# A change to a kernel

A Trainium2 kernel in raw Bass. Each change is traced through the code before it is run; then its result is given, and at the end why.

## The inputs

From the reference program:

~~~python
D_MODEL = 1024
BATCH = 1
SEQ = 256
DEPTH = 2
GRID_W = 64
CTX_LEN = 256
HEAD_DIM = 64
A_Q_HEADS = 8
A_KV_HEADS = 2
B_HEADS = 4
B_KEY_DIM = 128
B_VAL_DIM = 128
HGRN_CHUNK = 32
C_HEADS = 16
NA_ROWS = 8
NA_COLS = 16
D_FF = 2816
CONV_W = 3
ROPE_THETA = 10000.0
Q_BLOCK = 128
EPS = 1e-6
ATTN_SCALE = HEAD_DIM ** -0.5
HGRN_SCALE = B_KEY_DIM ** -0.5
N_EVEN = (DEPTH + 1) // 2
N_ODD = DEPTH // 2
A_Q_W = A_Q_HEADS * HEAD_DIM
A_KV_W = A_KV_HEADS * HEAD_DIM
B_K_W = B_HEADS * B_KEY_DIM
B_V_W = B_HEADS * B_VAL_DIM
EVEN_IN_W = A_Q_W + 2 * A_KV_W + 3 * B_K_W + 2 * B_V_W
EVEN_SPLITS = (A_Q_W, A_Q_W + A_KV_W, A_Q_W + 2 * A_KV_W, A_Q_W + 2 * A_KV_W + B_K_W,
               A_Q_W + 2 * A_KV_W + 2 * B_K_W, A_Q_W + 2 * A_KV_W + 3 * B_K_W,
               A_Q_W + 2 * A_KV_W + 3 * B_K_W + B_V_W)
EVEN_OUT_W = A_Q_W + B_V_W
C_W = C_HEADS * HEAD_DIM
MOBA_HEAD_DIM = 128
MOBA_HEADS = D_MODEL // (2 * MOBA_HEAD_DIM)
MOBA_BLOCK = 256
MOBA_TOPK = 3
GLA_DV = 128
def setup_inputs(seed=0):
    out = dict(first_inputs(seed))
    for name, value in second_inputs(seed + 1).items():
        if name != "x":
            out[name + "_2"] = value
    return out
def setup_inputs(seed=0):
    import zlib
    import numpy as np
    out = dict(_drawn_inputs(seed))
    spreads = {}
    factors = {'even_q_norm': 3.833,
     'even_k_norm': 3.525,
     'odd_rpb': 4.573,
     'ffn_conv_b': 2.834,
     'rpe_bias_2': 3.447,
     'ev_gk_b_2': 8.0,
     'ev_norm_2': 27.238,
     'od_a_log_2': 3.941,
     'od_norm_2': 31.352}
    for name, (base, spread) in spreads.items():
        noise = np.random.default_rng([zlib.crc32(name.encode()), seed]).standard_normal(out[name].shape)
        drawn = base * np.exp(spread * noise) if base else spread * noise
        out[name] = __import__('jax').numpy.asarray(drawn.astype(out[name].dtype))
    for name, factor in factors.items():
        out[name] = (out[name] * factor).astype(out[name].dtype)
    return out
~~~

## The kernel

This version passes the check below. Parts that the changes do not touch are left out, as marked.

~~~python
from contextlib import ExitStack
import numpy as np
import concourse.bass as bass
from concourse import mybir
F32 = mybir.dt.float32
ALU = mybir.AluOpType
ACT = mybir.ActivationFunctionType
AX = mybir.AxisListType.X
# ... lines 9 to 15 stand in the diff
COLS = {}
_n = 0
# ... lines 18 to 30 left out
class Queues:
    def __init__(self, nc, ctx):
        self.nc, self.ctx = nc, ctx
        self.q = {e: [] for e in "pvags"}
        self.sem = {e: ctx.enter_context(nc.semaphore("done_" + e)) for e in "pvag"}
# ... lines 36 to 41 stand in the diff
        return name
    def wait(self, e, toks):
        for t in toks:
            if t is None:
                continue
            if isinstance(t, list):
                self.wait(e, t)
                continue
            s, v = t
            if v == 0:
                continue
            if self.seen[e].get(s, 0) >= v:
                continue
            self.seen[e][s] = v
            self.q[e].append(lambda eng, s=self.sem[s], v=v: eng.wait_ge(s, v))
    def op(self, e, f, *w):
        self.wait(e, w)
# ... lines 59 to 68 stand in the diff
        self.n[sem] += 16
        self.q[e].append(lambda eng, s=self.sem[sem]: eng.dma_start(out, in_).then_inc(s, 16))
# ... lines 71 to 76 stand in the diff
        op, quiet = Q.op, Q.quiet
        def sb(name, shape):
            return ctx.enter_context(nc.sbuf_tensor(name, shape, F32))
        ring = sb("ring", [128, RING, SLOT])
        X = sb("X", [128, 4, 1024])
        HT = sb("HT", [128, 8, 512])
        arena = sb("arena", [128, ARENA])
        ident = sb("ident", [128, 128])
        ones = sb("ones", [128, 128])
# ... lines 86 to 91 stand in the diff
        free = [None] * 8
        bank_at = [0]
# ... lines 94 to 97 left out
        Q.new_sem("small")
        Q.new_sem("outs")
        top = [0]
        def carve(*shape):
            n = int(np.prod(shape))
            a = top[0]
            top[0] += n
            assert top[0] <= ARENA, top[0]
            v = arena[:, a:a + n]
            if len(shape) == 2:
                return v.rearrange("p (a b) -> p a b", b=shape[1])
            if len(shape) == 3:
                return v.rearrange("p (a b c) -> p a b c", b=shape[1], c=shape[2])
            return v
        st_top = [0]
        def cstat(n):
            a = st_top[0]
            st_top[0] += n
# ... lines 116 to 122 stand in the diff
            st_top[0] = 0
            for i in range(8):
                free[i] = None
        def load(dst, src, *w):
            return Q.dma("g", "small", dst, src, *w)
        jobs = [0]
        released = {}
        def weights(*parts):
# ... lines 131 to 137 stand in the diff
                tok = Q.dma("s", f"w{s}", dst(ring[:, s, :]), src)
            return i, ring[:, s, :], tok
# ... lines 140 to 143 left out
        def release(i):
            released[i] = Q.now("p")
        def bank(banks=range(8)):
            banks = list(banks)
            b = banks[bank_at[0] % len(banks)]
            bank_at[0] += 1
            return b
        def mm(o, l, r, start, stop, *w):
            quiet("p", lambda e: e.matmul(o, l, r, start=start, stop=stop), *w)
        def mmi(o, l, r, start, stop, *w):
            return op("p", lambda e: e.matmul(o, l, r, start=start, stop=stop), *w)
        def tr(o, i, *w):
            k = i.shape[0]
            return op("p", lambda e: e.transpose(o, i, ident[0:k, 0:k]), *w)
        def vtt(o, a, b, f, *w, e="v"):
            return op(e, lambda g: g.tensor_tensor(o, a, b, f), *w)
        def vts(o, a, s1, s2, f1, f2, *w, e="v"):
            if f2 is None:
                return op(e, lambda g: g.tensor_scalar(o, a, s1, None, f1), *w)
            return op(e, lambda g: g.tensor_scalar(o, a, s1, s2, f1, f2), *w)
        def stt(o, a, s, b, f1, f2, *w):
            return op("v", lambda g: g.scalar_tensor_tensor(out=o, in0=a, scalar=s, in1=b, op0=f1, op1=f2), *w)
        def red(o, a, f, *w):
            return op("v", lambda g: g.tensor_reduce(o, a, AX, f), *w)
        def recip(o, a, *w):
            return op("v", lambda g: g.reciprocal(o, a), *w)
        def vcopy(o, a, *w, e="v"):
            return op(e, lambda g: g.tensor_copy(o, a), *w)
        def act(o, a, f, *w, scale=1.0, bias=0.0, accum=None):
            if accum is None:
                return op("a", lambda g: g.activation(o, a, f, scale=scale, bias=bias), *w)
            return op("a", lambda g: g.activation(o, a, f, scale=scale, bias=bias, accum_out=accum), *w)
        def copy(e, o, a, *w):
            if e == "a":
                return act(o, a, ACT.Copy, *w)
            return vcopy(o, a, *w, e=e)
        def bc(ap, n, at):
            shape = list(ap.shape)
            return ap.unsqueeze(at).broadcast_to(shape[:at] + [n] + shape[at:])
        def col(name, i, n):
            return colp[:, COLS[name] + i:COLS[name] + i + n]
        def row(name, n, i=0):
            return rowp[:, ROWS[name] + i:ROWS[name] + i + n]
# ... lines 187 to 195 left out
        load(X[:, 0:2, :], xv)
        tI = load(X[:, 2:4, :], cv)
# ... lines 198 to 204 stand in the diff
            for j in range(12):
                i, wt, tw = wtile(src[:, 512 * j:512 * j + 512], 8, 512)
                for m in range(4):
                    o = bk[:, (j * 4 + m) * 2:(j * 4 + m) * 2 + 2]
                    for k in range(8):
                        f = mmi if k == 7 else mm
# ... lines 211 to 217 stand in the diff
            t = vtt(dg, bc(ident[:, :], 8, 1), bc(c, 128, 2), MUL, *w)
# ... lines 219 to 225 left out
        def transposed(tiles, norm, sc, sh):
# ... lines 227 to 234 left out
            for i, t in enumerate(tiles):
# ... lines 236 to 240 left out
                for h in range(2):
# ... lines 242 to 246 left out
                    for c in range(4):
                        k = 4 * h + c
                        o, a = HT[:, k, 128 * t:128 * t + 128], ps[b][:, 128 * c:128 * c + 128]
                        if h == 0:
                            z = vts(o, a, sc(t)[:, k:k + 1], sh(t)[:, k:k + 1], MUL, ADD, tt_)
                        else:
# ... lines 253 to 259 stand in the diff
                for k in range(kc):
                    f = mmi if k == kc - 1 else mm
                    tm = f(ps[b][:, 0:n], lhs(k, t), wt[:, k, c0:c0 + n], k == 0, k == kc - 1, tw, free[b])
                free[b] = evac(t, ps[b][:, 0:n], tm)
        def lin_col(wt, tw, c0, m, rhs, kc, ntok, evac, banks=range(8)):
# ... lines 265 to 272 left out
            def f(t, p, tok):
                flip[0] ^= 1
                return copy("va"[flip[0]], dst(t), p, tok)
            return f
        def evc(dst):
            def f(p, tok):
                flip[0] ^= 1
                return copy("va"[flip[0]], dst, p, tok)
            return f
        def attention(items, scale, nbuf=4):
            P = carve(nbuf, 512)
# ... lines 284 to 287 left out
            S = {}
# ... lines 289 to 355 left out
        def even_mixer():
            W, WO = A["even_w_in"][0], A["even_w_out"][0]
            G_ = carve(4, 512)
# ... lines 359 to 362 left out
            AA = carve(4, 768)
# ... lines 364 to 380 left out
            for dst, c in ((Z[0], 1280), (Z[1], 1792), (V, 2304), (G_, 2816)):
                i, wt, tw = wtile(W[:, c:c + 512], 8, 512)
                if dst is G_:
                    lin_tok(wt, tw, 0, 512, ht_tok, 8, range(4), lambda t, p, tok: act(G_[:, t, :], p, ACT.Silu, tok))
# ... lines 385 to 391 stand in the diff
            cs = carve(2, 64)
# ... lines 393 to 412 left out
            for t in range(4):
                b = bank()
                for h in range(4):
                    t_ = tr(ps[b][:, 128 * h:128 * h + 128], AA[:, t, 128 * h:128 * h + 128], Q.now("v"), free[b])
                free[b] = copy("v", QT[:, :, 128 * t:128 * t + 128], ps[b][:, :].rearrange("p (h c) -> p h c", c=128), t_)
# ... lines 418 to 424 stand in the diff
                B0 = 64 * kv
                for grp in range(2):
                    k0 = 0 if grp == 0 else 256
                    t0 = 2 * grp
                    items.append(dict(
                        q=lambda qt, B0=B0, pr=pr, t0=t0: QT[B0:B0 + 64, pr, 128 * (t0 + qt):128 * (t0 + qt) + 128],
                        k=KT[B0:B0 + 64, k0:512], nk=512 - k0, bias=None,
                        v=lambda kt, k0=k0, kv=kv: AA[:, k0 // 128 + kt, 640 + 64 * kv:704 + 64 * kv],
# ... lines 433 to 439 stand in the diff
            O = carve(4, 512)
# ... lines 441 to 444 left out
            S = carve(512)
# ... lines 446 to 448 left out
            for d in range(2):
# ... lines 450 to 470 left out
                for n, c in enumerate(order):
# ... lines 472 to 524 left out
                    if n < 3:
                        tkl = Q.now("p")
                    if d == 0:
# ... lines 528 to 534 stand in the diff
                tq = heads_rstd(O[:, t, :], 4, 128, 1.0 / 128, EPS, SQ[:, t, :], ss[:, 4 * t:4 * t + 4])
# ... lines 536 to 538 left out
                tq = vtt(O[:, t, :], O[:, t, :], G_[:, t, :], MUL, tq)
                b = bank()
# ... lines 541 to 547 stand in the diff
        def project_out(WO, OT, tiles):
            Y = Yh[0] = carve(4, 1024)
            for h in range(2):
                i, wt, tw = wtile(WO[:, 512 * h:512 * h + 512], 8, 512)
# ... lines 552 to 558 stand in the diff
            DG = carve(8, 128)
            SQ = carve(1024)
# ... lines 561 to 566 left out
            for t in tiles:
                act(SQ, Y[:, t, :], ACT.Square, Q.now("a"), accum=ss[:, t:t + 1])
            tq = rstd_of(ss[:, 0:len(tiles)], len(tiles), 1.0 / 1024, EPS, Q.now("a"))
# ... lines 570 to 576 stand in the diff
            WU, WD = A["ffn_w_up"][l], A["ffn_w_down"][l]
            HID = carve(22, NT)
            CB = carve(4, NT)
            cbf = [None] * 4
            for j in range(11):
# ... lines 582 to 588 left out
                for s in range(2):
# ... lines 590 to 606 left out
                    t = act(CB[:, rg, :], CB[:, rg, :], ACT.Silu, done[1])
# ... lines 608 to 614 stand in the diff
                bs = [4 * h + t for t in tiles]
                for q in range(3):
                    kc = (8, 8, 6)[q]
                    i, wt, tw = wtile(WD[1024 * q:1024 * q + 128 * kc, 512 * h:512 * h + 512], kc, 512)
                    for t in tiles:
                        for k in range(kc):
                            f = mmi if k == kc - 1 else mm
                            tm = f(ps[bs[t]][:, :], HID[:, 8 * q + k, 128 * t:128 * t + 128], wt[:, k, :],
                                   q == 0 and k == 0, q == 2 and k == kc - 1, tw)
# ... lines 624 to 630 stand in the diff
            W, WO = A["odd_w_qkv"][0], A["odd_w_out"][0]
# ... lines 632 to 640 left out
            for j in range(2):
# ... lines 642 to 644 left out
                release(i)
            for j in range(2):
# ... lines 647 to 659 stand in the diff
            gone = {}
            got = {}
# ... lines 662 to 676 left out
        def residual_ln(j, gname, bname, l):
# ... lines 678 to 684 left out
            for t in range(2):
# ... lines 686 to 689 left out
                a = vts(X[:, t, :], X[:, t, :], sm[:, 2 + t:3 + t], None, SUB, None, a)
                a = act(Y[:, t, :], X[:, t, :], ACT.Square, a, accum=ss[:, t:t + 1])
# ... lines 692 to 698 stand in the diff
            VM, GV, GG = carve(2, 512), carve(2, 512), carve(2, 512)
# ... lines 700 to 703 left out
            G = carve(2, 256)
# ... lines 705 to 724 left out
            lin_tok(wt, tw, 0, 512, ht_tok, 8, range(2), lambda t, p, tok: act(GG[:, t, :], p, ACT.Silu, tok))
            release(i)
# ... lines 727 to 733 stand in the diff
                tm = mmi(ps[b][:, 0:256], LR[0:16, 128 * t:128 * t + 128], W2[0:16, :], True, True, tw2)
                vtt(G[:, t, :], ps[b][:, 0:256], row("gkb", 256), ADD, tm)
            L_ = carve(2, 256)
            fl = lambda a: a.rearrange("p a b -> p (a b)")
            t = act(fl(L_), fl(G), ACT.Abs, Q.now("v"))
            t = act(fl(L_), fl(L_), ACT.Exp, t, scale=-1.0)
# ... lines 740 to 746 stand in the diff
            S = carve(2, 128)
            O = carve(2, 512)
# ... lines 749 to 800 left out
            readout(O, 4, GG, "evn", OT, 4, range(2))
            BI = carve(4, 512)
# ... lines 803 to 809 stand in the diff
            ss = cstat(nh * 2)
            SQ = carve(nh * 128)
            for t in tiles:
# ... lines 813 to 817 left out
                for q in range(nh // 4):
                    b = bank()
                    for h in range(4):
                        x0 = 512 * q + 128 * h
# ... lines 822 to 828 stand in the diff
            QC, KC, VC = QKV
            GATE = carve(2, 1024)
# ... lines 831 to 848 left out
            for j in range(2):
                i, wt, tw = wtile(W[:, 3072 + 512 * j:3584 + 512 * j], 8, 512)
                lin_tok(wt, tw, 0, 512, ht_tok, 8, range(2),
                        lambda t, p, tok, j=j: act(GATE[:, t, 512 * j:512 * j + 512], p, ACT.Silu, tok))
                release(i)
# ... lines 854 to 860 stand in the diff
            fl = lambda a: a.rearrange("p a b -> p (a b)")
# ... lines 862 to 885 left out
            SQ, RN = carve(512), carve(512)
            for D in (QC, KC):
                for j in range(4):
# ... lines 889 to 891 left out
                    tm = mmi(ps[b][:, :], ones[:, :], SQ, True, True, t)
                    t = vts(RN, ps[b][:, :], EPS, None, ADD, None, tm)
# ... lines 894 to 900 stand in the diff
                        b = bank()
# ... lines 902 to 908 stand in the diff
            E, T, U, W1, B_, ATT, KBG, VB, WV, KCT, QG, KEND, S = (carve(4, 128) for _ in range(13))
            scale = 128 ** -0.5
# ... lines 911 to 917 left out
            for gq in range(2):
                h0 = 4 * gq
                for t in range(2):
# ... lines 921 to 969 left out
                    for c in range(2):
# ... lines 971 to 984 left out
                        if t == 0 or c == 0:
# ... lines 986 to 990 left out
                            else:
                                for h in range(4):
# ... lines 993 to 1021 stand in the diff
                vts(gt, v, thr, None, ALU.is_gt, None)
                vts(eq, v, thr, None, ALU.is_equal, None)
                red(s[:, 0:1], gt, ADD)
                vts(s[:, 1:2], s[:, 0:1], -1.0, float(k), MUL, ADD)
# ... lines 1026 to 1070 stand in the diff
                    wt = half(g)(slot)
                    b = 2 * r + g
                    for m in range(2):
                        for k in range(8):
                            f = mmi if k == 7 else mm
                            tm = f(ps[b][:, 256 * m:256 * m + 256], wt[:, k, 128 * m:128 * m + 128], h2(k),
# ... lines 1077 to 1136 stand in the diff
            for half in range(2):
# ... lines 1138 to 1140 left out
                Q.wait("a", [t])
# ... lines 1142 to 1149 left out
        for l in range(2):
# ... lines 1151 to 1153 left out
            for half in range(2):
# ... lines 1155 to 1159 left out
                Q.wait("v", [Q.now("v")])
                Q.wait("a", [Q.now("v")])
# ... lines 1162 to 1176 left out
        Q.wait("s", [t])
# ... lines 1178 to 1195 left out
        def _(e):
# ... lines 1197 to 1204 stand in the diff
    c["rope"] = np.concatenate([np.cos(ang), np.sin(ang)], 1).astype(np.float32)
# ... lines 1206 to 1249 left out
        A[name] = I[name]
def kernel(**inputs):
    import concourse.bacc as _bacc
    from concourse.bass_utils import run_bass_kernel_spmd as _run
    I = {k: np.asarray(v) for k, v in inputs.items()}
    A = shape_constants()
# ... lines 1256 to 1276 left out
        A[name] = I[name]
# ... lines 1278 to 1281 left out
    for name, a in A.items():
        a = np.ascontiguousarray(a)
        arrays[f"in_{name}"] = a
        aps[name] = nc.dram_tensor(f"in_{name}", a.shape, mybir.dt.from_np(a.dtype), kind="ExternalInput").ap()
    if STAGE == 0:
        aps["cws"] = nc.dram_tensor("cws", [2, 64, 256], F32, kind="Internal").ap()
# ... lines 1288 to 1291 left out
~~~

## The check

Each version is built for the chip and then run in the instruction-level simulator with its race detector on. The run must end, and the outputs must be finite and agree with the reference within bounds. A version can fail by a data race, a semaphore race, a deadlock, NaN or inf, wrong values, a read of memory that it has not written, or a refusal by the build. The simulator fills memory that was never written with NaN and refuses most reads of bytes that still belong to an earlier tile.

## Change 1, to the kernel above

~~~diff
--- before.py
+++ after.py
@@ -9,7 +9,8 @@
 MUL, ADD, SUB, MAX, MIN = ALU.mult, ALU.add, ALU.subtract, ALU.max, ALU.min
 RING = 5
 SLOT = 4096
-ARENA = 22100
+ARENA = 22000
+CAP = 64
 EPS = 1e-6
 ALPHA = float(4 ** 0.25)
 NEXP = 64
@@ -36,6 +37,7 @@
         self.n = {e: 0 for e in "pvag"}
         self.seen = {e: {} for e in "pvags"}
         self.chained = "vag"
+        self.pe_count = 0
     def new_sem(self, name):
         self.sem[name] = self.ctx.enter_context(self.nc.semaphore(name))
         self.n[name] = 0
@@ -59,10 +61,12 @@
         if e in self.chained:
             self.wait(e, [(e, self.n[e])])
         self.n[e] += 1
+        self.pe_count += e == "p"
         self.q[e].append(lambda eng, s=self.sem[e]: f(eng).then_inc(s, 1))
         return (e, self.n[e])
     def quiet(self, e, f, *w):
         self.wait(e, w)
+        self.pe_count += e == "p"
         self.q[e].append(lambda eng: f(eng))
     def dma(self, e, sem, out, in_, *w):
         self.wait(e, w)
@@ -71,6 +75,28 @@
         return (sem, self.n[sem])
     def now(self, e):
         return (e, self.n[e])
+    def enter_if(self, flag, tok, name):
+        self.wait("s", [tok])
+        saved = (self.q, self.sem, self.n, self.seen)
+        self.q = {e: [] for e in "pvags"}
+        self.sem = {k: self.ctx.enter_context(self.nc.semaphore(f"{name}_{k}")) for k in self.sem}
+        self.n = {k: 0 for k in self.sem}
+        self.seen = {e: {} for e in "pvags"}
+        self.flag = flag
+        return saved
+    def wait_outer(self, e, saved, tok):
+        s, v = saved[1][tok[0]], tok[1]
+        self.q[e].append(lambda eng: eng.wait_ge(s, v))
+    def leave_if(self, saved):
+        body, flag = self.q, self.flag
+        self.q, self.sem, self.n, self.seen = saved
+        def run(eng, inner):
+            v = eng.value_load(flag, min_val=0, max_val=1 << 20)
+            with eng.If(v > 0):
+                for f in inner:
+                    f(eng)
+        for e in "pvags":
+            self.q[e].append(lambda eng, inner=body[e]: run(eng, inner))
 def program(nc, A, out):
     with ExitStack() as ctx:
         Q = Queues(nc, ctx)
@@ -86,6 +112,7 @@
         colp = sb("colp", [128, NCOL])
         rowp = sb("rowp", [128, NROW])
         mod = sb("mod", [128, 48, 2])
+        flag = ctx.enter_context(nc.sbuf_tensor("flag", [128, 2], mybir.dt.int32))
         csil = sb("csil", [128, 8, 4])
         st = sb("st", [128, 256])
         ps = [ctx.enter_context(nc.psum_tensor(f"ps{i}", [128, 512], F32)) for i in range(8)]
@@ -116,7 +143,8 @@
             assert st_top[0] <= 256
             return st[:, a:a + n]
         small_open = [None]
-        def fence():
+        def fence(name=""):
+            MARKS.append((name, Q.pe_count))
             toks = [Q.now(e) for e in "pvag"] + [Q.now("small")]
             for e in "pvag":
                 Q.wait(e, toks)
@@ -131,7 +159,7 @@
             i = jobs[0]
             jobs[0] += 1
             s = i % RING
-            if i >= RING:
+            if i - RING in released:
                 Q.wait("s", [released.pop(i - RING)])
             tok = None
             for dst, src in parts:
@@ -198,7 +226,9 @@
         op("v", lambda g: g.memset(ones[:, :], 1.0))
         for i, nm in enumerate(("c", "c_ctx", "c_2", "c_2")):
             act(csil[:, :, i], col(nm, 0, 8), ACT.Silu, tI)
-        fence()
+        fence("rstd_of")
+        def mod_of(l):
+            return mod
         def modulate(src, bname, l, which):
             b = bank()
             bk = ps[b]
@@ -211,7 +241,7 @@
                         t = f(o, wt[:, k, m * 128:m * 128 + 128], csil[:, k, which:which + 2], k == 0, k == 7, tw)
                 release(i)
             vtt(mod[:, :, :], bk[:, 0:96].rearrange("p (a b) -> p a b", b=2), bc(col(bname, 48 * l, 48), 2, 2), ADD, t)
-            fence()
+            fence("modulate")
         def scaled(dst, j, which, wname, l):
             return stt(dst, mod[:, 8 * j:8 * j + 8, which], 1.0, col(wname, 8 * l, 8), ADD, MUL)
         def spread(dst, c, dg, *w):
@@ -253,7 +283,7 @@
                             z = act(o, a, ACT.Identity, tt_, scale=sc(t)[:, k:k + 1], bias=sh(t)[:, k:k + 1])
                     free[b] = z
                 used[i % 2] = tt_
-            fence()
+            fence("transposed")
         def lin_tok(wt, tw, c0, n, lhs, kc, tiles, evac, banks=range(8)):
             for t in tiles:
                 b = bank(banks)
@@ -385,7 +415,7 @@
                 else:
                     lin_tok(wt, tw, 0, 512, ht_tok, 8, range(4), ev(lambda t, dst=dst: dst[:, t, :]))
                 release(i)
-            fence()
+            fence("e")
             OT = HT
             SQ = carve(640)
             ROT = carve(2, 320)
@@ -418,7 +448,7 @@
                 b = bank()
                 t_ = tr(ps[b][:, 0:128], AA[:, t, 512:640], free[b])
                 free[b] = copy("a", KT[:, 128 * t:128 * t + 128], ps[b][:, 0:128], t_)
-            fence()
+            fence("e")
             items = []
             for h in range(8):
                 kv, pr = h // 4, h % 4
@@ -433,7 +463,7 @@
                         nd=64, base=64 * (h % 2),
                         out=OT[64 * (h % 2):64 * (h % 2) + 64, h // 2, 256 * grp:256 * grp + 256]))
             attention(items, 0.125)
-            fence()
+            fence("e")
             top[0] = keep
             GG = carve(4, 512)
             KTT = carve(4, 512)
@@ -528,7 +558,7 @@
                         free[bo] = copy("v", O[:, c, :], ps[bo][:, :], Q.now("p"))
                     else:
                         free[bo] = vtt(O[:, c, :], O[:, c, :], ps[bo][:, :], ADD, Q.now("p"))
-                fence()
+                fence("e")
             ss = cstat(16)
             SQ = GG
             for t in range(4):
@@ -541,7 +571,7 @@
                 for h in range(4):
                     t_ = tr(ps[b][:, 128 * h:128 * h + 128], O[:, t, 128 * h:128 * h + 128], tq, free[b])
                 free[b] = copy("a", OT[:, 4:8, 128 * t:128 * t + 128], ps[b][:, :].rearrange("p (h c) -> p h c", c=128), t_)
-            fence()
+            fence("e")
             top[0] = 0
             project_out(WO, OT, range(4))
         Yh = [None]
@@ -552,7 +582,7 @@
                 lin_tok(wt, tw, 0, 512, lambda k, t: OT[:, k, 128 * t:128 * t + 128], 8, tiles,
                         ev(lambda t: Y[:, t, 512 * h:512 * h + 512]))
                 release(i)
-            fence()
+            fence("project_out")
         def residual_rms(j, wname, l, tiles):
             Y = Yh[0]
             R = carve(2, 1024)
@@ -570,7 +600,7 @@
             for t in tiles:
                 a = stt(Y[:, t, :], Y[:, t, :], ss[:, t:t + 1], R[:, t // 2, :], MUL, MUL, tq, tg)
                 vtt(X[:, t, :], X[:, t, :], Y[:, t, :], ADD, a)
-            fence()
+            fence("residual_rms")
         def conv_ffn(l, tiles):
             NT = 128 * len(tiles)
             ns = len(tiles) // 2
@@ -608,7 +638,7 @@
                     t = vtt(HID[:, m, :], CB[:, rg, :], CB[:, ra, :], MUL, t, done[0], e="g")
                     cbf[ra] = cbf[rg] = t
                 release(i)
-            fence()
+            fence("e")
             top[0] = 22 * NT
             Y = Yh[0] = carve(4, 1024)
             for h in range(2):
@@ -624,7 +654,7 @@
                         if q == 2:
                             copy("va"[t % 2], Y[:, t, 512 * h:512 * h + 512], ps[bs[t]][:, :], tm)
                     release(i)
-            fence()
+            fence("e")
             if len(tiles) == 4:
                 top[0] = 0
         def odd_mixer():
@@ -647,13 +677,13 @@
                 i, wt, tw = wtile(W[:, 2048 + 512 * j:2560 + 512 * j], 8, 512)
                 lin_tok(wt, tw, 0, 512, ht_tok, 8, range(4), ev(lambda t, j=j: V[:, t, 512 * j:512 * j + 512]))
                 release(i)
-            fence()
+            fence("odd_mixer")
             OT = HT
             attention(biased(BI, A["bias1"], 16, lambda h, qt: QT[64 * (h % 2):64 * (h % 2) + 64, h // 2, 128 * qt:128 * qt + 128],
                              lambda h: KT[64 * (h % 2):64 * (h % 2) + 64, h // 2, :], 512,
                              lambda h, kt: V[:, kt, 64 * h:64 * h + 64], 64,
                              lambda h: 64 * (h % 2), lambda h: OT[64 * (h % 2):64 * (h % 2) + 64, h // 2, 0:256]), 0.125)
-            fence()
+            fence("odd_mixer")
             top[0] = 0
             project_out(WO, OT, range(2))
         def biased(BI, src, nh, q, k, nk, v, nd, base, outf):
@@ -692,7 +722,7 @@
                 a = rstd_of(ss[:, t:t + 1], 1, 1.0 / 1024, 1e-5, a)
                 a = stt(X[:, t, :], X[:, t, :], ss[:, t:t + 1], R[:, 1, :], MUL, MUL, a, t2)
                 vtt(X[:, t, :], X[:, t, :], R[:, 2, :], ADD, a, t3)
-            fence()
+            fence("residual_ln")
         def moba_gla():
             W, WO = A["ev_w_in_2"][0], A["ev_w_out_2"][0]
             QM, KM = carve(4, 256), carve(4, 256)
@@ -727,7 +757,7 @@
             i, wt, tw = wtile(W[:, 3072:3088], 8, 16)
             lin_col(wt, tw, 0, 16, h2, 8, 256, lambda p, tok: vcopy(LR[0:16, :], p, tok))
             release(i)
-            fence()
+            fence("moba_gla")
             OT = HT
             for t in range(2):
                 b = bank()
@@ -740,7 +770,7 @@
             t = act(fl(L_), fl(L_), ACT.Ln, t, bias=1.0)
             t = stt(fl(G), fl(G), 0.0, fl(L_), MIN, SUB, t)
             tg = vts(fl(G), fl(G), 1.0 / 16, None, MUL, None, t)
-            fence()
+            fence("moba_gla")
             EB, EN, QE, KE = (carve(2, 128) for _ in range(4))
             KEND = carve(256)
             AT = carve(4, 64)
@@ -803,7 +833,7 @@
             attention(biased(BI, A["bias2"], 4, lambda h, qt: QM[:, h, 128 * qt:128 * qt + 128], lambda h: KM[:, h, :],
                              256, lambda h, kt: VM[:, kt, 128 * h:128 * h + 128], 128, lambda h: 0,
                              lambda h: OT[:, h, 0:256]), 128 ** -0.5)
-            fence()
+            fence("moba_gla")
             top[0] = 0
             project_out(WO, OT, range(2))
         def readout(O, nh, G, wname, OT, c0, tiles):
@@ -822,7 +852,7 @@
                         t_ = tr(ps[b][:, 128 * h:128 * h + 128], O[:, t, x0:x0 + 128], tq, free[b])
                     free[b] = copy("a", OT[:, c0 + 4 * q:c0 + 4 * q + 4, 128 * t:128 * t + 128],
                                    ps[b][:, :].rearrange("p (h c) -> p h c", c=128), t_)
-            fence()
+            fence("readout")
         def deltanet():
             W, WO = A["od_w_in_2"][0], A["od_w_out_2"][0]
             QKV = [carve(8, 256) for _ in range(3)]
@@ -854,7 +884,7 @@
             i, wt, tw = wtile(W[:, 4096:4112], 8, 16)
             lin_tok(wt, tw, 0, 16, ht_tok, 8, range(2), lambda t, p, tok: vcopy(BA[:, t, :], p, tok))
             release(i)
-            fence()
+            fence("e")
             VT = HT[:, 0:4, :].rearrange("p (t a) b -> p t (a b)", t=2)
             KT = HT[:, 4:8, :].rearrange("p (t a) b -> p t (a b)", t=2)
             O = VT
@@ -894,7 +924,7 @@
                     t = act(RN, RN, ACT.Ln, t)
                     t = act(RN, RN, ACT.Exp, t, scale=-0.5)
                     vtt(dv, dv, RN, MUL, t)
-            fence()
+            fence("e")
             for D, dst in ((KC, KT), (VC, VT)):
                 for t in range(2):
                     for q in range(2):
@@ -902,7 +932,7 @@
                         for h in range(4):
                             tm = tr(ps[b][:, 128 * h:128 * h + 128], D[:, 4 * q + h, 128 * t:128 * t + 128], free[b])
                         free[b] = copy("va"[q], dst[:, t, 512 * q:512 * q + 512], ps[b][:, :], tm)
-            fence()
+            fence("e")
             top[0] -= 1024
             vc = fl(VC)
             EGR, ET, AA, AAT = (vc[:, 512 * i:512 * i + 512].rearrange("p (h c) -> p h c", c=128) for i in range(4))
@@ -993,29 +1023,40 @@
                                     ts = stt(S[:, h, :], S[:, h, :], EGR[:, h, 64 * c + 63:64 * c + 64],
                                              ps[b][:, 128 * h:128 * h + 128], MUL, ADD, tm)
                             free[b] = ts
-            fence()
+            fence("each")
             OT = QC
             readout(O, 8, GATE, "odn", OT, 0, range(2))
             top[0] = 2048
             project_out(WO, OT, range(2))
             return
         def moe(l):
-            CWB = carve(NEXP, 256)
-            SG = carve(2, 512)
-            HI = carve(2, 512)
-            lo = top[0]
-            SC, SEL, MS, GT, EQ, CU = (carve(2, 64) for _ in range(6))
+            OVW = carve(2, 64)
+            base = top[0]
+            TRI, IOTA = carve(128), carve(64)
+            tc = load(TRI, A["cst"][:, 128:256])
+            tc = load(IOTA, A["cst"][:, 256:320])
+            XG = carve(2, 8, 512)
+            SEL = carve(2, 2, 512)
+            SEW = carve(2, 2, 512)
+            YB = carve(2, 1024)
+            SGT = carve(2, 256)
+            HID = carve(2, 256)
+            TT = carve(2, 512)
+            SG, HI = carve(512), carve(512)
+            SC, SL, MS, GT, EQ, CU, RK = (carve(2, 64) for _ in range(7))
             M8 = carve(2, 64)
             GS, GM, G8 = carve(2, 8), carve(2, 8), carve(2, 8)
             sv = cstat(16)
+            cscale = carve(8)
+            vts(cscale, mod_of(1)[:, 32:40, 0], 1.0, None, ADD, None)
+            cshift = mod_of(1)[:, 24:32, 0]
+            fl = lambda a: a.rearrange("p a b -> p (a b)")
+            h2 = lambda k: HT[:, k, 0:256]
             i, wt, tw = wtile(A["moe_router_w_2"][l], 8, 64)
             lin_tok(wt, tw, 0, 64, ht_tok, 8, range(2), lambda t, p, tok: act(SC[:, t, :], p, ACT.Exp, tok, scale=-1.0),
                     banks=(0, 1))
             release(i)
-            fl = lambda a: a.rearrange("p a b -> p (a b)")
-            t_ = vts(fl(SC), fl(SC), 1.0, None, ADD, None, Q.now("a"))
-            t_ = recip(fl(SC), fl(SC), t_)
-            vtt(SEL, SC, bc(row("rb", 64, 64 * l), 2, 1), ADD, t_)
+            tsc = Q.now("a")
             def choose(mask, v, k, v8, gt, eq, cu, s):
                 op("v", lambda g: g.max(v8, v))
                 thr = v8[:, k - 1:k]
@@ -1026,45 +1067,203 @@
                 op("v", lambda g: g.tensor_tensor_scan(cu, ones[:, 0:v.shape[1]], eq, 0.0, MUL, ADD))
                 stt(eq, cu, s[:, 1:2], eq, ALU.is_le, MUL)
                 return vtt(mask, gt, eq, ADD)
+            def shared():
+                half = lambda i: (lambda sl: sl[:, 2048 * i:2048 * i + 2048].rearrange("p (k n) -> p k n", n=256))
+                i, slot, tw = weights((half(0), A["sh_w_gate_2"][l].rearrange("(k p) n -> p k n", p=128)),
+                                      (half(1), A["sh_w_up_2"][l].rearrange("(k p) n -> p k n", p=128)))
+                tok = []
+                for g in range(2):
+                    wt = half(g)(slot)
+                    for m in range(2):
+                        for k in range(8):
+                            f = mmi if k == 7 else mm
+                            tm = f(ps[2 + g][:, 256 * m:256 * m + 256], wt[:, k, 128 * m:128 * m + 128], h2(k),
+                                   k == 0, k == 7, tw, free[2 + g])
+                    tok.append(tm)
+                release(i)
+                return tok
+            def shared_down(tok):
+                a = act(SG, ps[2][:, :], ACT.Silu, tok[0])
+                free[2] = a
+                t = free[3] = vtt(HI, SG, ps[3][:, :], MUL, a, tok[1])
+                i, slot, tw = weights((lambda sl: sl[:, 0:2048].rearrange("p (k n) -> p k n", n=1024),
+                                       A["sh_w_down_2"][l].rearrange("(k p) n -> p k n", p=128)))
+                wt = slot.rearrange("p (k n) -> p k n", n=1024)
+                hv = HI.rearrange("p (f t) -> p f t", t=256)
+                for tt_ in range(2):
+                    for h in range(2):
+                        for f in range(2):
+                            quiet("p", lambda e, o=ps[4 + 2 * tt_ + h][:, :], a=hv[:, f, 128 * tt_:128 * tt_ + 128],
+                                  b=wt[:, f, 512 * h:512 * h + 512], s=f == 0:
+                                  e.matmul(o, a, b, start=s, stop=False, skip_group_check=True), tw, t)
+                op("p", lambda e: e.matmul(ps[0][0:32, 0:32], ident[0:32, 0:32], ident[0:32, 0:32], start=True, stop=True),
+                   free[0])
+                release(i)
+            tok = shared()
+            t_ = vts(fl(SC), fl(SC), 1.0, None, ADD, None, tsc)
+            t_ = recip(fl(SC), fl(SC), t_)
+            vtt(SL, SC, bc(row("rb", 64, 64 * l), 2, 1), ADD, t_)
+            shared_down(tok)
             for t in range(2):
                 m8 = M8[:, t, :].rearrange("p (g k) -> p g k", k=8)
                 for g in range(8):
-                    op("v", lambda e, t=t, g=g, m8=m8: e.max(m8[:, g, :], SEL[:, t, 8 * g:8 * g + 8]))
+                    op("v", lambda e, t=t, g=g, m8=m8: e.max(m8[:, g, :], SL[:, t, 8 * g:8 * g + 8]))
                 vtt(GS[:, t, :], m8[:, :, 0], m8[:, :, 1], ADD)
                 choose(GM[:, t, :], GS[:, t, :], 4, G8[:, t, :], GT[:, t, 0:8], EQ[:, t, 0:8], CU[:, t, 0:8], sv[:, 0:2])
-                gb = bc(GM[:, t, :], 8, 2)
                 e8 = lambda a: a[:, t, :].rearrange("p (g k) -> p g k", k=8)
-                vtt(e8(MS), e8(SEL), gb, MUL)
+                vtt(e8(MS), e8(SL), bc(GM[:, t, :], 8, 2), MUL)
                 vts(GS[:, t, :], GM[:, t, :], -1.0, 1e30, ADD, MUL)
                 vtt(e8(MS), e8(MS), bc(GS[:, t, :], 8, 2), ADD)
-                choose(MS[:, t, :], MS[:, t, :], 6, G8[:, t, :], GT[:, t, :], EQ[:, t, :], CU[:, t, :], sv[:, 0:2])
-                vtt(MS[:, t, :], MS[:, t, :], SC[:, t, :], MUL)
+                tm_ = choose(SL[:, t, :], MS[:, t, :], 6, G8[:, t, :], GT[:, t, :], EQ[:, t, :], CU[:, t, :], sv[:, 0:2])
+                vtt(MS[:, t, :], SL[:, t, :], SC[:, t, :], MUL)
                 red(sv[:, 2:3], MS[:, t, :], ADD)
                 vts(sv[:, 2:3], sv[:, 2:3], 1e-20, None, ADD, None)
                 recip(sv[:, 3:4], sv[:, 2:3])
                 tq = vts(MS[:, t, :], MS[:, t, :], sv[:, 3:4], 2.5, MUL, MUL)
-            tw_ = tq
-            def route():
-                tm = tr(ps[2][0:64, 0:128], MS[:, 0, :], tw_)
-                tm = tr(ps[2][0:64, 128:256], MS[:, 1, :])
-                t = free[2] = vcopy(CTB[0:64, :], ps[2][0:64, 0:256], tm)
-                t = Q.dma("g", "small", A["cws"][l], CTB[0:64, :], t)
-                Q.wait("g", [t])
-                src = A["cws"][l:l + 1, :, :].rearrange("a e t -> a (e t)").broadcast_to([128, NEXP * 256])
-                return Q.dma("g", "small", fl(CWB), src)
+            a = mmi(ps[1][:, 0:64], TRI, SL[:, 0, :], True, True, tm_, tc, free[1])
+            mm(ps[1][:, 64:128], TRI, SL[:, 1, :], True, False)
+            a = mmi(ps[1][:, 64:128], ones[:, :], SL[:, 0, :], False, True)
+            a = stt(fl(RK), ps[1][:, 0:128], 1.0, fl(SL), ADD, MUL, a)
+            free[1] = a
+            a = vts(fl(RK), fl(RK), -1.0, None, ADD, None, a)
+            a = vts(fl(GT), fl(RK), float(CAP), None, ALU.is_ge, None, a)
+            b_ = vtt(fl(OVW), fl(GT), fl(MS), MUL, a, tq)
+            b_ = red(sv[:, 4:5], fl(GT), ADD, a)
+            a = mmi(ps[1][:, 0:1], ones[:, :], sv[:, 4:5], True, True, b_, free[1])
+            tflag = free[1] = vcopy(flag[:, l:l + 1], ps[1][:, 0:1], a)
+            bfree = [None, None]
+            sel_t = {}
+            gat = {}
+            def select(q):
+                r = q % 2
+                for t in range(2):
+                    sv_ = SEL[:, r, t, :].rearrange("p (e c) -> p e c", c=64)
+                    a = vtt(sv_, bc(IOTA, 8, 1), bc(RK[:, t, 8 * q:8 * q + 8], 64, 2), ALU.is_equal, bfree[r])
+                    wv = SEW[:, r, t, :].rearrange("p (e c) -> p e c", c=64)
+                    a = vtt(wv, sv_, bc(MS[:, t, 8 * q:8 * q + 8], 64, 2), MUL, a, bfree[r], e="g")
+                sel_t[q] = [a, Q.now("v")]
+            def gather(q, k):
+                r = q % 2
+                b = bank((0, 1, 2, 3))
+                mm(ps[b][:, :], X[:, 0, 128 * k:128 * k + 128], SEL[:, r, 0, :], True, False, free[b], sel_t[q])
+                a = mmi(ps[b][:, :], X[:, 1, 128 * k:128 * k + 128], SEL[:, r, 1, :], False, True)
+                free[b] = act(XG[:, r, k, :], ps[b][:, :], ACT.Identity, a, bfree[r], scale=cscale[:, k:k + 1],
+                              bias=cshift[:, k:k + 1])
+                gat[q] = free[b]
+            hid, hfree, tts, ttfree, ys, yfree, downs = {}, [None] * 2, {}, [None] * 2, {}, [None] * 2, {}
+            def up(j):
+                q, r = j // 4, j % 2
+                half = lambda i: (lambda sl: sl.rearrange("p (k n) -> p k n", n=512)[:, :, 256 * i:256 * i + 256])
+                got = []
+                for s in range(2):
+                    n = 2 * j + s
+                    got.append(weights((half(0), A["moe_w_gate_2"][l, n].rearrange("(k p) n -> p k n", p=128)),
+                                       (half(1), A["moe_w_up_2"][l, n].rearrange("(k p) n -> p k n", p=128))))
+                b = bank((0, 1, 2, 3))
+                for k in range(8):
+                    for s in range(2):
+                        i, slot, tw = got[s]
+                        x0 = 128 * (j % 4) + 64 * s
+                        f = mmi if k == 7 else mm
+                        tm = f(ps[b][64 * s:64 * s + 64, :], XG[:, q % 2, k, x0:x0 + 64],
+                               slot.rearrange("p (k n) -> p k n", n=512)[:, k, :], k == 0, k == 7, tw, free[b], gat[q])
+                release(got[0][0])
+                release(got[1][0])
+                if j % 4 == 3:
+                    bfree_gather[q % 2] = tm
+                a = act(SGT[:, r, :], ps[b][:, 0:256], ACT.Silu, tm, hid.get(j - 2))
+                free[b] = hid[j] = vtt(HID[:, r, :], SGT[:, r, :], ps[b][:, 256:512], MUL, a, hfree[r])
+            bfree_gather = [None, None]
+            def turn(j):
+                q, r = j // 4, j % 2
+                b = bank((0, 1, 2, 3))
+                for f in range(2):
+                    tr(ps[b][:, 128 * f:128 * f + 128], HID[:, r, 128 * f:128 * f + 128], hid[j], free[b], ttfree[r])
+                for t in range(2):
+                    x0 = 128 * (j % 4)
+                    tm = tr(ps[b][:, 256 + 128 * t:384 + 128 * t], SEW[:, q % 2, t, x0:x0 + 128])
+                hfree[r] = tm
+                if j % 4 == 3:
+                    bfree[q % 2] = [tm, bfree_gather[q % 2]]
+                free[b] = tts[j] = copy("a", TT[:, r, :], ps[b][:, :], tm, ttfree[r])
+            def down(j):
+                r = j % 2
+                i, slot, tw = weights((lambda sl: sl.rearrange("p (k n) -> p k n", n=1024),
+                                       A["moe_w_down_2"][l, 2 * j:2 * j + 2].rearrange("e (k p) n -> p (e k) n", p=128)))
+                wt = slot.rearrange("p (k n) -> p k n", n=1024)
+                for h in range(2):
+                    b = bank((0, 1, 2, 3))
+                    for f in range(2):
+                        for s in range(2):
+                            fn = mmi if f == 1 else mm
+                            tm = fn(ps[b][64 * s:64 * s + 64, :], TT[:, r, 128 * f + 64 * s:128 * f + 64 * s + 64],
+                                    wt[:, 2 * s + f, 512 * h:512 * h + 512], f == 0, f == 1, tw, tts[j], free[b])
+                    free[b] = copy("v", YB[:, r, 512 * h:512 * h + 512], ps[b][:, :], tm, yfree[r])
+                ys[j] = free[b]
+                release(i)
+            def scatter(j):
+                r = j % 2
+                for t in range(2):
+                    for h in range(2):
+                        tm = op("p", lambda e, o=ps[4 + 2 * t + h][:, :], a=TT[:, r, 256 + 128 * t:384 + 128 * t],
+                                b=YB[:, r, 512 * h:512 * h + 512]:
+                                e.matmul(o, a, b, start=False, stop=j == 31, skip_group_check=True), ys[j])
+                yfree[r] = ttfree[r] = tm
+            select(0)
+            for k in range(8):
+                gather(0, k)
+            for j in range(32 + 3):
+                q = j // 4
+                if j < 32:
+                    up(j)
+                    if j % 4 == 1 and q < 7:
+                        select(q + 1)
+                if 2 <= j < 34:
+                    down(j - 2)
+                if j >= 3:
+                    scatter(j - 3)
+                if 1 <= j < 33:
+                    turn(j - 1)
+                if j < 32 and q < 7:
+                    for k in ((), (0, 1), (2, 3, 4), (5, 6, 7))[j % 4]:
+                        gather(q + 1, k)
+            fence("moe")
+            top[0] = base
+            general(l, OVW, tflag)
+            top[0] = 0
+            Y = Yh[0] = carve(4, 1024)
+            for t in range(2):
+                for h in range(2):
+                    copy("va"[h], Y[:, t, 512 * h:512 * h + 512], ps[4 + 2 * t + h][:, :])
+            fence("moe")
+        def general(l, OVW, tflag):
+            CWB = carve(NEXP, 256)
+            SG = carve(2, 512)
+            HI = carve(2, 512)
             CTB = carve(256)
-            gu = {}
+            fl = lambda a: a.rearrange("p a b -> p (a b)")
+            outer = Q.now("p")
+            saved = Q.enter_if(flag[0:1, l:l + 1], tflag, f"g{l}")
+            saved_jobs, saved_rel = jobs[0], dict(released)
+            Q.wait_outer("s", saved, outer)
+            jobs[0] = 0
+            released.clear()
+            for i in range(RING):
+                released[i - RING] = None
+            tm = tr(ps[2][0:64, 0:128], OVW[:, 0, :])
+            tm = tr(ps[2][0:64, 128:256], OVW[:, 1, :])
+            t = free[2] = vcopy(CTB[0:64, :], ps[2][0:64, 0:256], tm)
+            t = Q.dma("g", "small", A["cws"][l], CTB[0:64, :], t)
+            Q.wait("g", [t])
+            src = A["cws"][l:l + 1, :, :].rearrange("a e t -> a (e t)").broadcast_to([128, NEXP * 256])
+            routed = Q.dma("g", "small", fl(CWB), src)
             hid = {}
             hifree = [None, None]
             h2 = lambda k: HT[:, k, 0:256]
+            half = lambda i: (lambda sl: sl[:, 2048 * i:2048 * i + 2048].rearrange("p (k n) -> p k n", n=256))
             def up(n):
-                if n == 0:
-                    wg, wu = A["sh_w_gate_2"][l], A["sh_w_up_2"][l]
-                else:
-                    wg, wu = A["moe_w_gate_2"][l, n - 1], A["moe_w_up_2"][l, n - 1]
-                half = lambda i: (lambda sl: sl[:, 2048 * i:2048 * i + 2048].rearrange("p (k n) -> p k n", n=256))
-                i, slot, tw = weights((half(0), wg.rearrange("(k p) n -> p k n", p=128)),
-                                      (half(1), wu.rearrange("(k p) n -> p k n", p=128)))
+                i, slot, tw = weights((half(0), A["moe_w_gate_2"][l, n].rearrange("(k p) n -> p k n", p=128)),
+                                      (half(1), A["moe_w_up_2"][l, n].rearrange("(k p) n -> p k n", p=128)))
                 tok = []
                 r = n % 2
                 for g in range(2):
@@ -1077,60 +1276,43 @@
                                    k == 0, k == 7, tw, free[b])
                     tok.append(tm)
                 release(i)
-                a = act(SG[:, r, :], ps[2 * r][:, :], ACT.Silu, tok[0], hid.get(n - 2))
-                free[2 * r] = a
-                if n == 0:
-                    t = vtt(HI[:, r, :], SG[:, r, :], ps[1][:, :], MUL, a, tok[1])
-                    free[1] = t
-                else:
-                    t = vtt(SG[:, r, :], SG[:, r, :], ps[2 * r + 1][:, :], MUL, a, tok[1])
-                    free[2 * r + 1] = t
-                    t = vtt(HI[:, r, :].rearrange("p (f t) -> p f t", t=256),
-                            SG[:, r, :].rearrange("p (f t) -> p f t", t=256), bc(CWB[:, n - 1, :], 2, 1), MUL,
-                            t, routed, hifree[r], e="g")
-                hid[n] = t
-            down_at = {}
+                a = free[2 * r] = act(SG[:, r, :], ps[2 * r][:, :], ACT.Silu, tok[0], hid.get(n - 2))
+                t = free[2 * r + 1] = vtt(SG[:, r, :], SG[:, r, :], ps[2 * r + 1][:, :], MUL, a, tok[1])
+                hid[n] = vtt(HI[:, r, :].rearrange("p (f t) -> p f t", t=256),
+                             SG[:, r, :].rearrange("p (f t) -> p f t", t=256), bc(CWB[:, n, :], 2, 1), MUL,
+                             t, routed, hifree[r], e="g")
+            at = {}
             def down(n):
-                if n == 0:
-                    i, slot, tw = weights((lambda sl: sl[:, 0:2048].rearrange("p (k n) -> p k n", n=1024),
-                                           A["sh_w_down_2"][l].rearrange("(k p) n -> p k n", p=128)))
-                    off = 0
-                elif n % 2 == 1:
-                    wd = A["moe_w_down_2"][l, n - 1:n + 1]
-                    i, slot, tw = weights((lambda sl: sl.rearrange("p (e k n) -> p (e k) n", k=2, n=1024),
-                                           wd.rearrange("e (k p) n -> p (e k) n", p=128)))
-                    down_at[n + 1] = (i, slot, tw)
-                    off = 0
-                else:
-                    i, slot, tw = down_at[n]
-                    off = 2
+                if n % 2 == 0:
+                    at[0] = weights((lambda sl: sl.rearrange("p (k n) -> p k n", n=1024),
+                                     A["moe_w_down_2"][l, n:n + 2].rearrange("e (k p) n -> p (e k) n", p=128)))
+                i, slot, tw = at[0]
                 wt = slot.rearrange("p (k n) -> p k n", n=1024)
                 r = n % 2
                 hv = HI[:, r, :].rearrange("p (f t) -> p f t", t=256)
                 for t in range(2):
                     for h in range(2):
                         for f in range(2):
-                            fn = mmi if f == 1 else mm
-                            tm = fn(ps[4 + 2 * t + h][:, :], hv[:, f, 128 * t:128 * t + 128],
-                                    wt[:, off + f, 512 * h:512 * h + 512], n == 0 and f == 0, n == NEXP and f == 1,
-                                    tw, hid[n])
+                            tm = op("p", lambda e, o=ps[4 + 2 * t + h][:, :], a=hv[:, f, 128 * t:128 * t + 128],
+                                    b=wt[:, 2 * r + f, 512 * h:512 * h + 512]:
+                                    e.matmul(o, a, b, start=False, stop=True, skip_group_check=True), tw, hid[n])
                 hifree[r] = tm
-                if n == 0 or n % 2 == 0:
+                if r == 1:
                     release(i)
-                return tm
             up(0)
-            routed = route()
-            for n in range(1, NEXP + 1):
+            for n in range(1, NEXP):
                 up(n)
                 down(n - 1)
-            tm = down(NEXP)
-            fence()
-            top[0] = 0
-            Y = Yh[0] = carve(4, 1024)
-            for t in range(2):
-                for h in range(2):
-                    copy("va"[h], Y[:, t, 512 * h:512 * h + 512], ps[4 + 2 * t + h][:, :], tm)
-            fence()
+            down(NEXP - 1)
+            toks = [Q.now(e) for e in "pvag"] + [Q.now("small")]
+            for e in "pvags":
+                Q.wait(e, toks)
+            Q.leave_if(saved)
+            jobs[0] = saved_jobs
+            released.clear()
+            released.update(saved_rel)
+            for i in range(8):
+                free[i] = None
         def second_layer(l):
             top[0] = 0
             modulate(A["ada_w_2"][l], "adab", l, 2)
@@ -1197,8 +1379,11 @@
             for f in Q.q["s"]:
                 f(e)
 STAGE = 0
+MARKS = []
 def shape_constants():
-    c = {"cst": np.eye(128, dtype=np.float32)}
+    i = np.arange(128)
+    c = {"cst": np.concatenate([np.eye(128), i[:, None] < i[None, :], np.broadcast_to(np.arange(64), (128, 64))], 1)
+         .astype(np.float32)}
     t = np.arange(256)
     inv = (np.float32(10000.0) ** (-np.arange(16, dtype=np.float32) / np.float32(16))).astype(np.float32)
     ang = np.concatenate([(t // 64).astype(np.float32)[:, None] * inv, (t % 64).astype(np.float32)[:, None] * inv], 1)
~~~

### Trace

1. Hunks in order.
- ARENA 22100→22000, CAP=64.
- `pe_count` and MARKS: Python counters only.
- `enter_if`, `wait_outer`, `leave_if`: a second set of queues and semaphores, run under a flag.
- `flag`: int32 [128,2] in SBUF.
- `fence(name)`: label.
- `weights` guard: `i >= RING` becomes `i - RING in released`.
- `moe`: shared expert into banks 4-7, ranks in bank 1, then select/gather/up/turn/down/scatter over banks 0-3.
- `general`: the old expert loop, weighted by OVW, inside the If.
- `cst`: now [128,320] (identity, strict triangle, iota).

2. Space. moe carves OVW 128, TRI+IOTA 192, XG 8192, SEL 2048, SEW 2048, YB 2048, SGT 512, HID 512, TT 1024, SG+HI 1024, seven of 128 = 896, M8 128, GS/GM/G8 48, cscale 8: 18808 floats. general starts at `top[0] = base`: 128+16384+1024+1024+256 = 18816. The old moe took 16384+1024+1024+768+128+48+256 = 19632 under 22100, so its start was at most 2468, and 2468+18816 = 21284 fits 22000. SBUF shrinks by 400 bytes and gains 8.

3. Does the new ring guard hide a missing release? Outer moe: router, shared and shared_down each release before the next job. In the main loop `up(j)` takes two jobs and releases both, `down` takes one and releases it, so job i-5 is always released before job i. In general: up0 job 0, up1 job 1, down0 job 2, up2 job 3, down1 releases 2, up3 job 4, down2 job 5 needs 0 (released), and up5 job 7 needs 2 (released). Keys -5..-1 hold None, which `wait` skips. No gap.

4. `release` uses `Q.now("p")`, but shared_down's matmuls are quiet. The added `op("p", ...)` on ps[0][0:32,0:32] follows them and raises the count. The Trainium skill says matmuls complete in program order, so its token covers them. It waits `free[0]`, the router's evacuation.

5. Rank arithmetic. TRI[k,m]=1 for k<m, so `TRI.T @ SL` counts earlier tokens; tile 1 adds ones·SL0. `(c+1)*SL-1` is -1 when unselected, otherwise the rank. GT is rank≥64, and OVW=GT·MS. SEL compares IOTA 0..63 with RK, so overflow and unselected entries match nothing. Each pair is handled exactly once. Bank 1 opens its second group only after the first is complete, so clearing bits loses nothing. Reuse of column 0 waits `free[1]`.

6. Who orders TRI, IOTA and cscale? The rank matmul waits `tc`, the full sum of both loads. Vector reads IOTA only after the `stt` that waited on that matmul. cscale is a Vector write; gather's PE waits `sel_t`, which holds `Q.now("v")`, and the activation waits on PE. All are covered.

7. PSUM accumulation. Shared down opens banks 4-7 with start at f=0 over 128 partitions and 512 columns. Scatter then uses start=False over the same area, so every bit is set and it adds. Nothing else in moe after shared_down starts a group in 4-7: the rank and flag matmuls use bank 1, and gather, up, turn and down use `bank((0,1,2,3))`. In `up`, s=0 and s=1 interleave two groups in one bank on partitions 0-63 and 64-127. The zero region is per quadrant, so each start clears only its own half. `down` is the same.

8. First trips. j=0: up(0) on XG[0]. j=1: up(1), select(1) with bfree[1]=None, turn(0), gather(1,0..1). j=2: up(2), down(0), turn(1), gather 2,3,4. j=3: up(3), down(1), scatter(0), turn(2), gather 5,6,7. j=4: up(4) waits gat[1], and turn(3) sets bfree[0]. j=5: select(2) writes r=0 and waits bfree[0], which holds turn(3)'s transpose and up(3)'s last matmul. Are the SEL reads of gather(0) covered? They precede turn(3) on PE. This closes.

9. Two-deep buffers.
- TT[r]: turn(j-1) follows scatter(j-3) in the same trip and waits ttfree.
- YB[r]: down(j-2) waits yfree from scatter(j-4), traced one trip earlier.
- HID[r]: up(j) waits hfree from turn(j-2).
- SGT[r]: waits hid[j-2].

Middle trip j=17: up(17), select(5), down(15), scatter(14), turn(16). Last trips: j=32 turn(31), down(30), scatter(29); j=33 down(31), scatter(30); j=34 scatter(31) with stop=True. All 32 pairs are scattered.

10. Indices. Experts 2j and 2j+1 sit at slots 128(j%4)+64s, matching `x0`. TT[:, 128f+64s] is [128 hidden, 64 slots] against wt index 2s+f, which is "(e k)". Transposed SEW is [slots, tokens], a valid lhsT for YB. Empty slots carry cshift, stay finite and get weight 0. gather rebuilds h as X(1+scale)+shift in place of HT; the call of `transposed` for this layer is left out, so absence of a norm there cannot be confirmed.

11. Is the flag read before its copy lands? p, v, a and g pass `fence("moe")`, which waits on Vector's count; s waits `tflag` in `enter_if`. All five reads are ordered. The count is an integer, converted to int32 by Vector reading PSUM, a legal form.

12. Inside the If. Waits bind the fresh semaphores because `s=self.sem[s]` is evaluated at append. s first waits outer p, so the whole ring is free before job 0. `free` is all None after the fence. The g-queue DMA over the arena comes after g's own fence, and OVW lies below base. The cws store is waited before its reload. At the end all five engines wait on the inner p, v, a, g and small counts, so the ring, banks 4-7 and the arena are quiet. If not taken, the fence and the restored `released` still stand. The final copies read banks 4,6 on Vector and 5,7 on Scalar: no shared bank.

13. Does the wider `cst` break the identity load? That load is left out; it must slice 0:128 to agree in shape. Printed lines do not show it, and no fault can be based on it.

14. Engine rules: g's multiply reads only SEL, MS and SEW in SBUF. Output bases 0 and 64 are legal column positions. Two times fifteen extra semaphores is small against the 256 on the core, of which some are reserved.

15. Weighing: no printed line yields a race, stale read or wrong index. The riskiest access is select(q+1) overwriting SEL/SEW, and with it XG, closed by `bfree[q % 2] = [tm, bfree_gather[q % 2]]`. Residual doubt lies in the unseen identity load, the unseen `transposed` call and the per-engine If. The forecast is a pass.

Verdict before the run: it passes the check (chance of passing: 75 in 100).

### Result

The version passed the check.

## Why change 1 passed

A near version failed with a data race:

~~~text
RaceCondition: Single-core race (core 0)
READ(arena) without proper synchronization with prior op WRITE(arena) which is Activation instruction #628, but this READ is only synchronized with Activation instructions through #627.
Prior Instruction I-22392 : ACT Activation wait:S[done_a]>=627 out=[dt.float32@arena_set+15680:[[22000, 128], [1, 512]]] in=[dt.float32@ps2_set:[[512, 128], [1, 512]], 0, 1, 0] func=ActivationFunctionType.Copy  update:S[done_a]++1
[cut]
~~~

From that version to this one:

~~~diff
--- before.py
+++ after.py
@@ -1221,4 +1221,6 @@
                 if 2 <= j < 34:
                     down(j - 2)
+                if j >= 3:
+                    scatter(j - 3)
                 if 1 <= j < 33:
                     turn(j - 1)
@@ -1226,6 +1228,4 @@
                     for k in ((), (0, 1), (2, 3, 4), (5, 6, 7))[j % 4]:
                         gather(q + 1, k)
-                if j >= 3:
-                    scatter(j - 3)
             fence("moe")
             top[0] = base
~~~

The easiest place to break is the two-deep `TT`. `turn(j-1)` writes the slot that `scatter(j-3)` reads: both indices have the same parity. The code's rule is that `ttfree[r]` protects a slot only if the reader is traced before the next writer. Here `scatter(j - 3)` stands before `turn(j - 1)`. It sets `yfree[r] = ttfree[r] = tm`, and the copy `tts[j] = copy("a", TT[:, r, :], ps[b][:, :], tm, ttfree[r])` waits on it.

The near version traced `scatter` last. At j=3 `turn(2)` found `ttfree[0]` still None and overwrote TT[0]. `scatter(0)` then read TT[0], waiting only on `ys[0]`, a token from before that copy.

The message fits. Carves up to HID total 128+192+8192+2048+2048+2048+512+512 = 15680, so `arena_set+15680` with 512 elements is TT[0] when moe starts at 0. The write is an ACT Copy from ps2, and the reader is synchronized only through 627. The message cuts off the reader; scatter's matmul at j=3 is the likely one.

Adding the missing wait would still be wrong: `scatter(0)` would use pair 2's transposed weights (not run). In the passing order PE waited `tts[0]` in `down(0)`, so `scatter(0)` reads pair 0's data.

On a chip. No chip run of this version is shown, and a pass in the simulator leaves that open.

The trace in hindsight. The forecast was right. Step 9 decided it: "turn(j-1) follows scatter(j-3) in the same trip and waits ttfree" is exactly what the near version lacked, and step 8 has the right order at j=3. Step 15 named `bfree` as the riskiest access instead; that line holds too.

Step 1 is false in "select/gather/up/turn/down/scatter over banks 0-3": `scatter` writes `ps[4 + 2 * t + h]`, banks 4 to 7, and `select` uses no bank. Step 7 has it right. Step 14 is loose in "reads only SEL, MS and SEW": the multiply in `select` reads SEL and MS and writes SEW; all three are in SBUF, so its conclusion stands.

The sums 18808, 18816 and 19632 recount correctly. Steps 10 and 13 left the `transposed` call and identity load open, and step 14's fifteen rests partly on left-out semaphore lines. The pass settles the first two for the simulator and shows that the semaphores fit.

To carry over. When a software pipeline reuses a two-deep buffer through Python-side free tokens, check in each trip that the old slot's last reader is traced before its next writer; a token not yet set makes the wait vanish.
